# A change to a kernel

A Trainium2 kernel in raw Bass. Each change is traced through the code before it is run; then its result is given, and at the end why.

## The inputs

From the reference program:

~~~python
D_MODEL = 1024
BATCH = 1
SEQ = 2048
DEPTH = 1
DEC_BATCH = 1
DEC_SEQ = 64
PAST_LEN = 1024
CHUNK = 64
A_HEADS = 6
A_HEAD_DIM = 64
A_WIDTH = A_HEADS * A_HEAD_DIM
A_PAST_CHUNKS = 8
A_PAST_ROWS = A_PAST_CHUNKS * CHUNK
A_BAND = A_PAST_ROWS + CHUNK
A_REL_MIN = -(CHUNK - 1)
A_REL_MAX = 128
A_REL_SIZE = A_REL_MAX - A_REL_MIN + 1
ATT_SCALE = A_HEAD_DIM ** -0.5
B_HEADS = 6
B_HEAD_DIM = 64
B_WIDTH = B_HEADS * B_HEAD_DIM
B_GROUPS = 2
B_HPG = B_HEADS // B_GROUPS
B_STATE = 128
B_CONV = 4
B_CONV_DIM = B_WIDTH + 2 * B_GROUPS * B_STATE
SSD_CHUNK = 128
C_GROUPS = 4
C_GROUP_DIM = 64
C_WIDTH = C_GROUPS * C_GROUP_DIM
C_CHUNK = 128
D_MIX = A_WIDTH + B_WIDTH + C_WIDTH
IN_SIZES = (A_WIDTH, A_WIDTH, A_WIDTH, B_WIDTH, B_CONV_DIM, B_HEADS, C_WIDTH, C_WIDTH)
N_IN = 3 * A_WIDTH + B_WIDTH + B_CONV_DIM + B_HEADS + 2 * C_WIDTH
D_FF = 2816
FFN_CONV = 3
DN_ALPHA = (2 * DEPTH) ** 0.25
DN_BETA = (8 * DEPTH) ** -0.25
LN_EPS = 1e-5
RMS_EPS = 1e-5
~~~

The reference program's inputs, by name, type and shape:

~~~text
x_prompt: float32 [1, 2048, 1024]
x_sample: float32 [1, 64, 1024]
cache_attn_k: float32 [1, 1, 512, 6, 64]
cache_attn_v: float32 [1, 1, 512, 6, 64]
state_ssm: float32 [1, 1, 6, 64, 128]
state_ssm_conv: float32 [1, 1, 3, 896]
state_ffn_conv: float32 [1, 1, 2, 5632]
ln_in_g: float32 [1024]
ln_in_b: float32 [1024]
w_in: float32 [1, 1024, 2950]
attn_rel_bias: float32 [1, 6, 192]
ssm_conv_w: float32 [1, 4, 896]
ssm_conv_b: float32 [1, 896]
ssm_dt_bias: float32 [1, 6]
ssm_a_log: float32 [1, 6]
ssm_d: float32 [1, 6]
gmlp_w: float32 [1, 4, 128, 128]
gmlp_b: float32 [1, 4, 128]
mix_norm_g: float32 [1, 1024]
w_out: float32 [1, 1024, 1024]
ln1_g: float32 [1, 1024]
ln1_b: float32 [1, 1024]
ffn_w_in: float32 [1, 1024, 5632]
ffn_conv_w: float32 [1, 3, 5632]
ffn_conv_b: float32 [1, 5632]
ffn_w_out: float32 [1, 2816, 1024]
ln2_g: float32 [1, 1024]
ln2_b: float32 [1, 1024]
~~~

## The kernel

This version passes the check below. Parts that the changes do not touch are left out, as marked.

~~~python
from contextlib import ExitStack
import concourse.bass as bass
from concourse import mybir
F32 = mybir.dt.float32
F32R = mybir.dt.float32r
ALU = mybir.AluOpType
ACT = mybir.ActivationFunctionType
AX_X = mybir.AxisListType.X
P = 128
D = 1024
KD = D // P
SEQ = 2048
NSMP = 64
ROWS = SEQ + NSMP
NT = SEQ // P
# ... lines 16 to 24 left out
DFF = 2816
KF = DFF // P
# ... lines 27 to 34 left out
def wait_if(eng, sem, value):
    if not isinstance(value, int) or value > 0:
        eng.wait_ge(sem, value)
def alone(eng):
    eng.nop(nofuse=True)
def tile_rows(t):
    if isinstance(t, int):
        return slice(t * P, t * P + (NSMP if t == NT else P))
# ... lines 43 to 49 stand in the diff
        return self.ctx.enter_context(self.nc.sbuf_tensor(f"{self.stage}_{name}", shape, dt))
    def ps(self, name, shape):
        return self.ctx.enter_context(self.nc.psum_tensor(f"{self.stage}_{name}", shape, F32))
    def sem(self, name):
        return self.nc.alloc_semaphore(f"{self.stage}_{name}")
# ... lines 55 to 60 left out
def make_identity(pool, ident, zero_done, ident_done):
    pool.memset(ident[:], 0.0).then_inc(zero_done, 1)
    pool.wait_ge(zero_done, 1)
    pool.affine_select(out=ident[:], in_=ident[:], compare_op=ALU.not_equal, fill=1.0, base=0,
# ... lines 65 to 71 stand in the diff
        w_raw = m.sb("w_raw", [P, KD, NW])
        w_hi, w_lo = m.sb("w_hi", [P, KD, NW], F32R), m.sb("w_lo", [P, KD, NW], F32R)
# ... lines 74 to 84 left out
        w_hi_done, w_lo_done = m.sem("w_hi_done"), m.sem("w_lo_done")
# ... lines 86 to 95 left out
        def half(t):
            return t // 2
        def tiles(eng, step):
            step(0, 0, 0)
            step(1, 1, 0)
            with eng.Fori(1, 7) as i:
# ... lines 102 to 105 left out
        with nc.Block() as block:
            @block.sync
            def _(sp):
                sp.dma_start(x[:, 0, :], d["x_prompt"][0:P, :]).then_inc(first_x_loaded, 16)
                for k in range(KD):
# ... lines 111 to 113 left out
                    for (c, n), a in zip(cols, at):
                        sp.dma_start(w_raw[:, k, a:a + n], d["w_in"][k * P:(k + 1) * P, c:c + n]).then_inc(w_loaded[k], 16)
                def step(t, p, i):
                    n = n_rows(t)
                    sp.wait_ge(xr_done, t + 1)
                    alone(sp)
                    sp.dma_start(d["x_rows"][tile_rows(t), :], xr[:n, p, :]).then_inc(xr_stored[p], 16)
                    sp.wait_ge(hi_done, t + 1)
                    alone(sp)
                    sp.dma_start(d["xt_hi"][:, :, tile_rows(t)], xt_hi[:, p, :, :n].bitcast(F32)).then_inc(xt_stored[p], 16)
                    sp.wait_ge(lo_done, t + 1)
                    alone(sp)
                    sp.dma_start(d["xt_lo"][:, :, tile_rows(t)], xt_lo[:, p, :, :n].bitcast(F32)).then_inc(xt_stored[p], 16)
                    sp.wait_ge(vdt_done, t + 1)
                    alone(sp)
                    sp.dma_start(d["v_rows"][tile_rows(t), :], v_out[:n, p, :]).then_inc(y_stored[p], 16)
                    sp.dma_start(d["dt_rows"][tile_rows(t), :], dt_out[:n, p, :HEADS]).then_inc(y_stored[p], 16)
                    sp.wait_ge(act_out_done, t + 1)
                    alone(sp)
                    sp.dma_start(d["z_rows"][tile_rows(t), :], z_out[:n, p, :]).then_inc(y_stored[p], 16)
                    sp.dma_start(d["uv_rows"][tile_rows(t), :], uv_out[:n, p, :]).then_inc(y_stored[p], 16)
# ... lines 135 to 140 left out
            def _(pool):
# ... lines 142 to 147 left out
                pool.wait_ge(w_hi_done, 1)
                load_x(1, 1)
                def step(t, p, i):
                    if not isinstance(t, int) or t + 2 <= NT:
                        pool.wait_ge(xg_done, t + 1)
                        alone(pool)
                        load_x(t + 2, p)
                tiles(pool, step)
            @block.scalar
            def _(act):
                def weights_hi(ks):
                    for k in ks:
                        act.wait_ge(w_loaded[k], 64)
                        act.copy(w_hi[:, k, :], w_raw[:, k, :]).then_inc(w_hi_done, 1)
# ... lines 162 to 178 left out
                def step(t, p, i):
                    n = n_rows(t)
                    if not isinstance(t, int) or t + 1 <= NT:
                        hi(t + 1, 1 - p, i + p)
                    if not isinstance(t, int) or t + 2 <= NT:
                        root(t + 2)
                    act.wait_ge(y_done, t + 1)
                    if not (isinstance(t, int) and t < 2):
                        act.wait_ge(y_stored[p], 64 * i)
                    y = ps_y[:, p]
                    act.activation(z_out[:n, p, 0:128], y[:n, 0, AW:512], ACT.Silu)
                    act.activation(z_out[:n, p, 128:AW], y[:n, 1, 0:256], ACT.Silu)
                    act.activation(uv_out[:n, p, CW:], y[:n, 1, 256:512], ACT.Gelu_apprx_tanh)
                    act.activation(uv_out[:n, p, :CW], y[:n, 2, HEADS:HEADS + CW],
                                   ACT.Gelu_apprx_tanh).then_inc(act_out_done, 1)
                tiles(act, step)
            @block.vector
            def _(dve):
                def weights_lo(ks):
                    for k in ks:
                        dve.wait_ge(w_hi_done, k + 1)
                        dve.tensor_tensor(w_lo[:, k, :], w_raw[:, k, :], w_hi[:, k, :].bitcast(F32),
                                          ALU.subtract).then_inc(w_lo_done, 1)
                def norm(t, p, i):
# ... lines 203 to 211 left out
                    alone(dve)
# ... lines 213 to 239 left out
                def step(t, p, i):
                    n = n_rows(t)
                    if not isinstance(t, int) or t + 1 <= NT:
                        lo(t + 1, 1 - p)
                    if not isinstance(t, int) or t + 2 <= NT:
                        norm(t + 2, p, i + 1)
                    dve.wait_ge(y_done, t + 1)
                    dve.wait_ge(act_out_done, t + 1)
                    if not (isinstance(t, int) and t < 2):
                        dve.wait_ge(y_stored[p], 64 * i)
                    dve.tensor_copy(v_out[:n, p, :], ps_y[:n, p, 0, 0:AW])
                    dve.tensor_copy(dt_out[:n, p, :HEADS], ps_y[:n, p, 2, 0:HEADS]).then_inc(vdt_done, 1)
                tiles(dve, step)
            @block.tensor
            def _(pe):
# ... lines 255 to 263 left out
                def step(t, p, i):
                    n = n_rows(t)
                    first = isinstance(t, int) and t == 0
                    if not first and (not isinstance(t, int) or t + 1 <= NT):
                        turn(t + 1, 1 - p)
                    pe.wait_ge(lo_done, t + 1)
                    if not (isinstance(t, int) and t < 2):
                        pe.wait_ge(vdt_done, t - 1)
                    outs = [(ps_y[:n, p, b, 0:w], 512 * b, w) for b, w in enumerate((512, 512, HEADS + CW))]
                    def product(k, x):
                        out, a, w = x
                        return products(pe, out, xt_hi[:, p, k, :n], xt_lo[:, p, k, :n],
                                        w_hi[:, k, a:a + w], w_lo[:, k, a:a + w], k == 0, k == KD - 1)
                    if first:
                        for k in range(KD):
                            if k == 6:
                                turn(1, 1)
                            pe.wait_ge(w_lo_done, k + 1)
                            for x in outs:
                                last = product(k, x)
                    else:
                        for x in outs:
                            for k in range(KD):
                                last = product(k, x)
                    last.then_inc(y_done, 1)
# ... lines 289 to 295 stand in the diff
        NM = (2 * AW + XBC) // P
        NQK = 2 * AW // P
# ... lines 298 to 309 left out
        w_hi_done, w_lo_done = m.sem("w_hi_done"), m.sem("w_lo_done")
# ... lines 311 to 319 left out
        def width(g):
            return ROWS - NG * GN if isinstance(g, int) and g == NG else GN
        def gcols(g):
            if isinstance(g, int):
                return slice(g * GN, g * GN + width(g))
            return bass.ds(g * GN, GN)
        def groups(eng, step):
            step(0, 0, 0)
            step(1, 1, 0)
            with eng.Fori(1, NG // 2) as i:
                step(2 * i, 0, i)
                step(2 * i + 1, 1, i)
            step(NG, 0, NG // 2)
        def scale(j):
            return HD ** -0.5 if j < NQK // 2 else 1.0
        def tail(g):
            return isinstance(g, int) and g == NG
        def xbc_count(g, j):
            return (NXBC + 1 - j % 2) // 2 * g + j // 2
        with nc.Block() as block:
            @block.sync
            def _(sp):
                for k in range(KD):
                    if k in (1, 3):
                        ks = slice(0, KD // 2) if k == 1 else slice(KD // 2, KD)
                        for part, to in (("xt_hi", xt_hi), ("xt_lo", xt_lo)):
                            sp.dma_start(to[:, 0, ks, :].bitcast(F32), d[part][:, ks, 0:GN]).then_inc(first_xt_loaded[k // 2], 16)
                    if k >= 4:
                        sp.wait_ge(w_hi_done, k - 3)
                        sp.wait_ge(w_lo_done, k - 3)
                    rows = slice(k * P, (k + 1) * P)
                    sp.dma_start(w_raw[:, k % 4, 0:2 * AW], d["w_in"][rows, 0:2 * AW]).then_inc(w_loaded[k % 4], 16)
                    sp.dma_start(w_raw[:, k % 4, 2 * AW:], d["w_in"][rows, X0:X0 + XBC]).then_inc(w_loaded[k % 4], 16)
                def step(g, p, i):
                    n = width(g)
                    for j in range(NQK):
                        sp.wait_ge(qk_lo_done, NQK * g + j + 1)
                        alone(sp)
                        rows = slice(j * P, (j + 1) * P)
                        sp.dma_start(d["qk_hi"][rows, gcols(g)], qk_hi[:, j % 2, :n].bitcast(F32)).then_inc(qk_stored[j % 2], 16)
                        sp.dma_start(d["qk_lo"][rows, gcols(g)], qk_lo[:, j % 2, :n].bitcast(F32)).then_inc(qk_stored[j % 2], 16)
                    for j in range(NXBC):
                        sp.wait_ge(silu_done, NXBC * g + j + 1)
                        alone(sp)
                        sp.dma_start(d["xbc_t"][:, j, gcols(g)], conv_out[:, j % 2, :n]).then_inc(xbc_stored[j % 2], 16)
                groups(sp, step)
                sp.wait_ge(conv_done, NXBC * (NG + 1))
# ... lines 367 to 371 left out
                for p in range(2):
                    sp.wait_ge(qk_stored[p], 32 * (NQK // 2) * (NG + 1))
                    sp.wait_ge(xbc_stored[p], 16 * xbc_count(NG + 1, p))
            @block.gpsimd
            def _(pool):
# ... lines 377 to 388 left out
                pool.wait_ge(w_hi_done, KD - 1)
# ... lines 390 to 399 left out
                def step(g, p, i):
                    if not isinstance(g, int) or g + 2 <= NG:
                        pool.wait_ge(y_done, NM * (g + 1))
                        load_xt(g + 2, p)
# ... lines 404 to 410 left out
            def _(act):
                for k in range(KD):
                    act.wait_ge(w_loaded[k % 4], 32 * (k // 4 + 1))
                    act.copy(w_hi[:, k, :], w_raw[:, k % 4, :]).then_inc(w_hi_done, 1)
# ... lines 415 to 444 left out
            def _(dve):
                for k in range(KD):
                    dve.wait_ge(w_hi_done, k + 1)
                    dve.tensor_tensor(w_lo[:, k, :], w_raw[:, k % 4, :], w_hi[:, k, :].bitcast(F32),
                                      ALU.subtract).then_inc(w_lo_done, 1)
                dve.wait_ge(small_loaded, 128)
                dve.wait_ge(halo_zeroed, 1)
                def step(g, p, i):
                    n = width(g)
                    for j in range(NQK):
# ... lines 455 to 457 left out
                        alone(dve)
# ... lines 459 to 489 left out
            def _(pe):
                def step(g, p, i):
# ... lines 492 to 494 left out
                    def product(j, k):
                        c = slice(j * P, (j + 1) * P)
# ... lines 497 to 501 left out
                    if first:
                        for k in range(KD):
                            if k % (KD // 2) == 0:
                                pe.wait_ge(first_xt_loaded[k // (KD // 2)], 32)
                            pe.wait_ge(w_lo_done, k + 1)
# ... lines 507 to 517 left out
class Band:
# ... lines 519 to 531 left out
    def key_cols(self, c, n):
        if self.smp:
            return slice(c, c + n) if c < CACHE else slice(SEQ + c - CACHE, SEQ + c - CACHE + n)
        at = self.first() * P + c
# ... lines 536 to 542 stand in the diff
        bias, bias_up = m.sb("bias", [P, HEADS, WIN]), m.sb("bias_up", [P, HEADS, WIN])
        ident, flip, ident_r = m.sb("ident", [P, P]), m.sb("flip", [P, P]), m.sb("ident_r", [P, HD], F32R)
# ... lines 545 to 550 left out
        NFIRST, REST = 3, 512
# ... lines 552 to 567 left out
        def tiles(eng, step, before_last=None):
# ... lines 569 to 572 left out
            with eng.Fori(LOOP0 // 2, LOOP1 // 2) as i:
# ... lines 574 to 580 left out
        def heads(eng, step, before_last=None):
            def tile_step(before, cur, after, p):
                for h in range(HEADS):
                    prev = (cur, p, h - 1) if h else (before, 1 - p, HEADS - 1) if before else None
                    nxt, nxt2 = [(cur, p, x) if x < HEADS else (after, 1 - p, x - HEADS) if after else None
                                 for x in (h + 1, h + 2)]
                    step(prev, (cur, p, h), nxt, nxt2)
            tiles(eng, tile_step, before_last)
        def tile_count(b, p, each, ahead=0):
            return each * (b.t // 2 + ahead) if isinstance(b.t, int) else each // 2 * (b.t - p) + each * ahead
        with nc.Block() as block:
            @block.sync
            def _(sp):
                toeplitz = bass.AP(d["rel_ext"].tensor, 0, [[1, P], [WIN + P, HEADS], [1, WIN]])
                sp.dma_start(bias_up[:], toeplitz).then_inc(bias_loaded, 16)
                by_head = {name: d[name].rearrange("(h f) c -> f h c", f=HD) for name in ("qk_hi", "qk_lo")}
                def load(b, p):
# ... lines 598 to 600 left out
                    for part, at in (("qk_hi", 0), ("qk_lo", HD)):
                        dst = q_smp[at:at + HD, :, :] if b.smp else q[at:at + HD, p, :, :]
                        sp.dma_start(dst.bitcast(F32), by_head[part][:, 0:HEADS, cols]).then_inc(done, 16)
                    for part, k_part in (("qk_hi", k_hi), ("qk_lo", k_lo)):
                        for at in (0, HD):
                            sp.dma_start(k_part[at:at + HD, :, cols].bitcast(F32), by_head[part][:, HEADS:, cols]).then_inc(done, 16)
                    blk = slice(b.t, b.t + 1) if isinstance(b.t, int) else bass.ds(b.t, 1)
                    sp.dma_start(v[:n, blk, :], d["v_rows"][cols, :].rearrange("(a p) w -> p a w", a=1)).then_inc(done, 16)
                load(Band(0), 0)
                def step(before, cur, after, p):
                    if after is not None:
                        wait_if(sp, s_done, HEADS * cur.t)
                        alone(sp) if not isinstance(cur.t, int) else None
                        load(after, 1 - p)
# ... lines 615 to 643 left out
                def step(before, cur, after, p):
                    if before is not None:
                        store_o(before, 1 - p)
# ... lines 647 to 698 left out
                def step(prev, cur, nxt, nxt2):
                    if nxt2:
                        add_bias(nxt2)
                    take_rest(cur)
                    if prev:
                        normalise(prev)
# ... lines 705 to 737 left out
                def step(prev, cur, nxt, nxt2):
                    if nxt:
                        exp(nxt)
                    take_pt(cur)
# ... lines 742 to 747 left out
            def _(pe):
# ... lines 749 to 773 left out
                def turn(x):
# ... lines 775 to 778 left out
                    for k in range(b.nb):
                        w = b.block_rows(k)
                        at = k * P if k < NFIRST else REST + (k - NFIRST) * P
# ... lines 782 to 784 left out
                        last = pe.transpose(ps_t[:w, at:at + b.nq], s[:b.nq, h % 3, k * P:k * P + w],
                                            ident[:b.nq, :b.nq])
                    last.then_inc(turned if b.nb <= NFIRST else rest_turned, 1)
                def out(x):
# ... lines 789 to 794 left out
                    for k in range(b.nb):
                        w = b.block_rows(k)
                        blk = b.block(k)
                        blk = blk if isinstance(blk, int) else bass.ds(blk, 1)
# ... lines 799 to 805 left out
                def step(prev, cur, nxt, nxt2):
                    if nxt2:
                        score(nxt2)
                    turn(cur)
                    if prev:
                        out(prev)
# ... lines 812 to 825 left out
                for b in range(5):
                    n = P if b < 4 else NSMP
                    dst = ps_s[:n, b // 2, (b % 2) * 512:(b % 2) * 512 + AW] if b < 4 else ps_t[:n, 0:AW]
                    cols = slice(SEQ - CACHE + b * P, SEQ - CACHE + b * P + n)
                    for h in range(HEADS):
                        c = slice(h * HD, (h + 1) * HD)
                        pe.matmul(dst[:, c], k_hi[:, h, cols], ident_r[:], start=True, stop=False)
                        last = pe.matmul(dst[:, c], k_lo[:, h, cols], ident_r[:], start=False, stop=True)
# ... lines 834 to 840 stand in the diff
        e, w2, num, den = m.sb("e", [P, NC_, HEADS]), m.sb("w2", [P, NC_, HEADS]), m.sb("num", [P, NC_, HEADS]), m.sb("den", [P, NC_, HEADS])
        dta, ncum, ecum, dts, etot = (m.sb("dta", [P, NC_, HEADS]), m.sb("ncum", [P, NC_, HEADS]), m.sb("ecum", [P, NC_, HEADS]),
# ... lines 843 to 871 left out
        def chunks(eng, step):
            for t in range(4):
                step(t, t, t % 2, 0)
            with eng.Fori(1, 3) as i:
# ... lines 876 to 879 left out
        def col(t):
            return slice(t, t + 1) if isinstance(t, int) else bass.ds(t, 1)
# ... lines 882 to 885 left out
        with nc.Block() as block:
            @block.sync
            def _(sp):
# ... lines 889 to 903 left out
                def step(t, b, p, i):
                    n = n_rows(t)
                    sp.wait_ge(oc_done, t + 1)
                    alone(sp)
                    sp.dma_start(d["mixed"][tile_rows(t), 2 * AW:], oc[:n, p, :]).then_inc(o_stored[p], 16)
                    sp.wait_ge(ob_done, t + 1)
                    alone(sp)
                    sp.dma_start(d["mixed"][tile_rows(t), AW:2 * AW], ob[:n, p, :]).then_inc(o_stored[p], 16)
                    if not isinstance(t, int) or t + 4 <= NT:
                        load(t + 4, b)
# ... lines 914 to 948 left out
                def step(t, b, p, i):
                    if not isinstance(t, int) or t + 1 <= NT:
                        scale(t + 1, 1 - p)
                    back(t, b, p, i)
# ... lines 953 to 979 left out
                def step(t, b, p, i):
                    if not isinstance(t, int) or t + 1 <= NT:
                        front(t + 1, 1 - p)
# ... lines 983 to 987 left out
            def _(dve):
# ... lines 989 to 1058 left out
                def step(t, b, p, i):
                    n = n_rows(t)
                    more = not isinstance(t, int) or t + 1 <= NT
# ... lines 1062 to 1079 left out
                    for g in range(CG):
                        c = slice(g * 64, g * 64 + 64)
# ... lines 1082 to 1089 left out
            def _(pe):
# ... lines 1091 to 1121 left out
                def step(t, b, p, i):
                    n = n_rows(t)
                    more = not isinstance(t, int) or t + 1 <= NT
                    if more:
# ... lines 1126 to 1128 left out
                    for g in range(2):
                        c = slice(3 * g * HD, 3 * (g + 1) * HD)
# ... lines 1131 to 1133 left out
                    for g in range(2):
                        c = slice(3 * g * HD, 3 * (g + 1) * HD)
# ... lines 1136 to 1139 left out
                    for h in range(HEADS):
                        c = slice(h * HD, (h + 1) * HD)
                        last = pe.matmul(ps_diag[:n, c], mix[:n, p, h, :n], xdt[:n, p, c], start=True, stop=True)
                    last.then_inc(diag_done, 1)
                    if more:
# ... lines 1145 to 1159 left out
                    last.then_inc(fin_turned, 1)
                chunks(pe, step)
# ... lines 1162 to 1168 stand in the diff
        g_mix, g_ln, b_ln = m.sb("g_mix", [P, D]), m.sb("g_ln", [P, D]), m.sb("b_ln", [P, D])
        mx, x, y = m.sb("mx", [P, 2, D]), m.sb("x", [P, 2, D]), m.sb("y", [P, 2, D])
# ... lines 1171 to 1178 left out
        w_hi_done, w_lo_done, vec_loaded, g_mix_loaded = m.sem("w_hi_done"), m.sem("w_lo_done"), m.sem("vec_loaded"), m.sem("g_mix_loaded")
# ... lines 1180 to 1189 left out
        def tiles(eng, step):
            step(0, 0, 0)
            step(1, 1, 0)
            with eng.Fori(1, 7) as i:
# ... lines 1194 to 1201 left out
        with nc.Block() as block:
            @block.sync
            def _(sp):
                def load_mx(t, p):
# ... lines 1206 to 1208 left out
                    alone(sp) if not early(t) else None
                    sp.dma_start(mx[:n, p, :], d["mixed"][tile_rows(t), :]).then_inc(mx_loaded[p], 16)
                def load_x(t, p):
# ... lines 1212 to 1214 left out
                    alone(sp) if not early(t) else None
# ... lines 1216 to 1222 left out
                def step(t, p, i):
                    if exists(t, 2):
                        load_mx(t + 2, p)
                    if exists(t, 2):
                        load_x(t + 2, p)
                tiles(sp, step)
                rows = slice(SEQ, ROWS)
# ... lines 1230 to 1237 left out
            def _(pool):
# ... lines 1239 to 1242 left out
                def store_yt(t, p):
                    n = n_rows(t)
                    pool.wait_ge(y_hi_done, t + 1)
                    alone(pool)
                    pool.dma_start(d["x1t_hi"][:, :, tile_rows(t)], yt_hi[:, p, :, :n].bitcast(F32)).then_inc(yt_stored[p], 16)
                    pool.wait_ge(y_lo_done, t + 1)
                    alone(pool)
                    pool.dma_start(d["x1t_lo"][:, :, tile_rows(t)], yt_lo[:, p, :, :n].bitcast(F32)).then_inc(yt_stored[p], 16)
                def step(t, p, i):
                    n = n_rows(t)
                    if not (isinstance(t, int) and t == NT):
                        pool.wait_ge(y_done, t + 1)
                        alone(pool)
                        pool.dma_start(d["x1_rows"][tile_rows(t), :], y[:n, p, :]).then_inc(y_stored[p], 16)
                    if not (isinstance(t, int) and t == 0):
                        store_yt(t - 1, 1 - p)
# ... lines 1259 to 1263 left out
            def _(act):
# ... lines 1265 to 1284 left out
                def weights_hi(ks):
                    for k in ks:
                        act.wait_ge(w_loaded[k], 16)
                        act.copy(w_hi[:, k, :], w_raw[:, k, :]).then_inc(w_hi_done, 1)
# ... lines 1289 to 1294 left out
                def step(t, p, i):
                    n = n_rows(t)
                    if exists(t, 1):
                        hi_m(t + 1, 1 - p)
                    if exists(t, 2):
                        squares(t + 2, p, i + 1)
                    act.wait_ge(var_done, t + 1)
                    act.activation(sd[:n, 1:2], sd[:n, 0:1], ACT.Sqrt).then_inc(sd_done, 1)
                    if not (isinstance(t, int) and t == 0):
                        hi_y(t - 1, 1 - p, i - 1 + p)
# ... lines 1305 to 1307 left out
            def _(dve):
# ... lines 1309 to 1332 left out
                def weights_lo(ks):
                    for k in ks:
                        dve.wait_ge(w_hi_done, k + 1)
                        dve.tensor_tensor(w_lo[:, k, :], w_raw[:, k, :], w_hi[:, k, :].bitcast(F32),
                                          ALU.subtract).then_inc(w_lo_done, 1)
# ... lines 1338 to 1343 left out
                def step(t, p, i):
# ... lines 1345 to 1361 left out
                    alone(dve)
# ... lines 1363 to 1380 left out
            def _(pe):
# ... lines 1382 to 1397 left out
                def step(t, p, i):
# ... lines 1399 to 1408 left out
                    if first:
                        for k in range(KD):
                            if k == 6:
                                turn_m(1, 1)
                            pe.wait_ge(w_lo_done, k + 1)
# ... lines 1414 to 1422 left out
                tiles(pe, step)
# ... lines 1424 to 1430 stand in the diff
        REST = SEQ - (NG - 1) * GW
        LASTW = REST + NSMP
        U = 2 * NG
        MT = 2 * KF
# ... lines 1435 to 1439 left out
        conv = m.sb("conv", [P, 2, GW])
        gate, h = m.sb("gate", [P, NG, GW]), m.sb("h", [P, 2, GW])
# ... lines 1442 to 1446 left out
        xt_loaded = [m.sem(f"xt_loaded{g}") for g in range(NG)]
        second_xt_loaded = m.sem("second_xt_loaded")
        w_loaded = [m.sem("w_loaded0"), m.sem("w_loaded1")]
        w_hi_done, w_lo_done = m.sem("w_hi_done"), m.sem("w_lo_done")
        mm_done, smp_done, tap0_done, smp_in_done, tap1_done, conv_done, gate_done, h_done = (
            m.sem("mm_done"), m.sem("smp_done"), m.sem("tap0_done"), m.sem("smp_in_done"), m.sem("tap1_done"), m.sem("conv_done"),
            m.sem("gate_done"), m.sem("h_done"))
# ... lines 1454 to 1462 stand in the diff
            return 2 * g + half if isinstance(j, int) and j == 0 else NG * half + g
        def split_next(j, v):
            if isinstance(j, int) and j == 0:
                return {U - 2: 0, U - 1: 1}.get(v)
            return {NG: 0, U - 1: 1}.get(v)
        def one(a, m_):
            return a[:, m_:m_ + 1] if isinstance(m_, int) else a[:, bass.ds(m_, 1)]
        def gwidth(g):
            return LASTW if g == NG - 1 else GW
        def stored_before(j, g):
            return ((NG + 1) // 2 if g % 2 == 0 else NG // 2) * j + g // 2
        with nc.Block() as block:
# ... lines 1475 to 1481 stand in the diff
                    for part, to in (("x1t_hi", xt_hi), ("x1t_lo", xt_lo)):
                        sp.dma_start(to[:, ks, H:H + GW].bitcast(F32), d[part][:, ks, 0:GW]).then_inc(done, 16)
                def load_xt(g):
                    c = slice(g * GW, g * GW + gwidth(g))
                    to = slice(H + g * GW, H + g * GW + gwidth(g))
# ... lines 1487 to 1493 left out
                load_w(0, 0)
                load_first_xt(slice(0, KD // 2), xt_loaded[0])
                load_first_xt(slice(KD // 2, KD), second_xt_loaded)
# ... lines 1497 to 1515 stand in the diff
                sp.wait_ge(states_stored, 32)
            @block.gpsimd
            def _(pool):
# ... lines 1519 to 1541 stand in the diff
                    act.wait_ge(w_loaded[half], 16 * (j + 1))
                    if isinstance(j, int) and j == 1:
                        act.wait_ge(mm_done, place(0, half, NG - 1) + 1)
                    else:
                        wait_if(act, mm_done, U * (j - 1) + NG * (half + 1))
                    act.copy(w_hi[:, half], w_raw[:, half]).then_inc(w_hi_done, 1)
                split_hi(0, 0)
                act.wait_ge(vec_turned, 1)
# ... lines 1550 to 1556 stand in the diff
                        mt = j + half * KF
                        n = REST if g == NG - 1 else GW
                        act.wait_ge(mm_done, u + 1)
                        if isinstance(j, int) and j == 0:
                            wait_if(act, (gate_done, h_done)[half], g)
                        else:
                            if v < 2:
                                act.wait_ge(h_done, NG * j)
                            if v >= NG + 2:
                                act.wait_ge(h_done, NG * j + v - NG - 1)
                            if 2 <= v < NG + 2:
                                act.wait_ge(gate_done, NG * j + v - 1)
                        if g == NG - 1:
                            act.copy(smp[:, half, H:], ps_y[:, v % 8, H + REST:H + LASTW])
                            last2 = ps_y[:, v % 8, REST:REST + 2 * NSMP].rearrange("p (a b) -> p a b", b=NSMP)[:, :, 0:2]
                            act.copy(one_state(mt), last2).then_inc(smp_done, 1)
                        alone(act)
                        act.activation(conv[:, v % 2, :n], ps_y[:, v % 8, 0:n], ACT.Identity,
                                       bias=one(vecs[:, 3, :], mt), scale=one(vecs[:, 0, :], mt)).then_inc(tap0_done, 1)
                        if half == 0:
# ... lines 1577 to 1597 stand in the diff
            @block.vector
            def _(dve):
                def split_lo(j, half):
                    dve.wait_ge(w_hi_done, 2 * j + half + 1)
                    dve.tensor_tensor(w_lo[:, half], w_raw[:, half], w_hi[:, half].bitcast(F32), ALU.subtract).then_inc(w_lo_done, 1)
# ... lines 1603 to 1605 left out
                def step(j, more):
                    for v in range(U):
                        half, g = group(j, v)
                        u = U * j + v
                        mt = j + half * KF
                        n = REST if g == NG - 1 else GW
# ... lines 1612 to 1614 left out
                        if g == NG - 1:
                            dve.wait_ge(smp_done, 2 * j + half + 1)
                            s = smp[:, half]
                            m_ = slice(mt, mt + 1) if isinstance(mt, int) else bass.ds(mt, 1)
                            dve.tensor_copy(s[:, 0:H], vecs[:, 4:6, m_].rearrange("p a b -> p (a b)")).then_inc(smp_in_done, 1)
                            dve.wait_ge(smp_in_done, 4 * (2 * j + half) + 1)
                            cs = c[:, REST:LASTW]
                            dve.tensor_scalar(cs, s[:, 0:NSMP], w0, b, ALU.mult, ALU.add).then_inc(smp_in_done, 1)
                            dve.wait_ge(smp_in_done, 4 * (2 * j + half) + 2)
                            dve.scalar_tensor_tensor(out=cs, in0=s[:, 1:1 + NSMP], scalar=w1, in1=cs, op0=ALU.mult,
                                                     op1=ALU.add).then_inc(smp_in_done, 1)
                            dve.wait_ge(smp_in_done, 4 * (2 * j + half) + 3)
# ... lines 1627 to 1630 left out
                        dve.wait_ge(tap1_done, u + 1)
                        dve.scalar_tensor_tensor(out=c[:, :n], in0=y[:, 2:2 + n], scalar=w2, in1=c[:, :n], op0=ALU.mult,
# ... lines 1633 to 1642 stand in the diff
                pe.wait_ge(vec_loaded, 64)
                for e in range(3):
                    last = pe.transpose(ps_y[:, 0, 2 * MT * e:2 * MT * (e + 1)], vec_rows[:, e, :], ident[0:2 * MT, 0:2 * MT])
# ... lines 1646 to 1652 stand in the diff
                            pe.wait_ge(xt_loaded[g], 32)
                        if g == 0:
                            pe.wait_ge(w_lo_done, 2 * j + half + 1)
                        wait_if(pe, conv_done, U * j + v - 1)
                        n = H + gwidth(g)
                        for k in range(KD):
                            if isinstance(j, int) and j == 0 and v == 0 and k == KD // 2:
                                pe.wait_ge(second_xt_loaded, 32)
                            last = products(pe, ps_y[:, v % 8, :n], w_hi[:, half, k, :], w_lo[:, half, k, :],
                                            xt_hi[:, k, g * GW:g * GW + n], xt_lo[:, k, g * GW:g * GW + n],
                                            k == 0, k == KD - 1)
                        last.then_inc(mm_done, 1)
                pairs(pe, step)
                pe.wait_ge(conv_done, U * KF)
                for e in range(2):
                    last = pe.transpose(ps_y[0:2 * MT, 0, e * P:(e + 1) * P],
                                        states[:, 2 * e:2 * e + 2, :].rearrange("p a b -> p (a b)"), ident[:])
# ... lines 1670 to 1676 stand in the diff
        w_hi, w_lo = m.sb("w_hi", [P, KF, D], F32R), m.sb("w_lo", [P, KF, D], F32R)
        h_raw = m.sb("h_raw", [P, RING, PK, P])
# ... lines 1679 to 1685 left out
        w_hi_done, w_lo_done, vec_loaded = m.sem("w_hi_done"), m.sem("w_lo_done"), m.sem("vec_loaded")
# ... lines 1687 to 1693 left out
        def tiles(eng, step):
            step(2, 0, 1)
            step(3, 1, 1)
            with eng.Fori(2, NT // 2) as i:
# ... lines 1698 to 1702 left out
        class Piece:
# ... lines 1704 to 1718 left out
        with nc.Block() as block:
            @block.sync
            def _(sp):
                def load_w(k):
                    if k >= NRAW:
                        sp.wait_ge(w_hi_done, k - NRAW + 1)
                        sp.wait_ge(w_lo_done, k - NRAW + 1)
                    sp.dma_start(raw[:, k % NRAW, :], d["ffn_w_out"][k * P:(k + 1) * P, :]).then_inc(w_loaded[k % NRAW], 16)
                def load_piece(t, c):
                    x = Piece(t, c)
                    wait_if(sp, h_lo_done, x.number - 2)
                    alone(sp) if not isinstance(t, int) else None
                    sp.dma_start(h_raw[:, x.slot, :, :x.n], d["h_t"][:, PK * c:PK * (c + 1), tile_rows(t)]).then_inc(h_loaded[x.slot], 16)
                def load_x(t, p):
                    sp.dma_start(y[:n_rows(t), p, :], d["x1_rows"][tile_rows(t), :]).then_inc(x_loaded[p], 16)
                for k in range(2):
                    load_w(k)
                for c in range(NPC):
                    load_piece(0, c)
                    load_piece(1, c)
                    for k in range(PK * (c + 1), min(PK * (c + 2), KF)):
                        load_w(k)
                sp.wait_ge(w_lo_done, KF)
# ... lines 1742 to 1745 left out
                def step(t, p, i):
                    for c in range(NPC):
                        load_piece(t, c)
                        if c == 8:
                            sp.wait_ge(y_stored[p], 16 * i)
                            alone(sp)
                            load_x(t, p)
                tiles(sp, step)
            @block.gpsimd
            def _(pool):
                def store(t, p):
                    n = n_rows(t)
                    pool.wait_ge(y_done, t + 1)
                    alone(pool)
# ... lines 1760 to 1764 left out
                def step(t, p, i):
                    store(t - 1, 1 - p)
# ... lines 1767 to 1771 left out
            def _(act):
# ... lines 1773 to 1776 left out
                for ks, pieces in first_pieces():
                    for k in ks:
                        act.wait_ge(w_loaded[k % NRAW], 16 * (k // NRAW + 1))
                        act.copy(w_hi[:, k, :], raw[:, k % NRAW, :]).then_inc(w_hi_done, 1)
                    for x in pieces:
                        hi(x)
                def step(t, p, i):
                    for c in range(NPC):
                        hi(Piece(t, c))
                        if c == 1 and is_tile(t, 2):
                            root(0)
                        if c == 4:
                            root(t - 1)
# ... lines 1790 to 1796 left out
            def _(dve):
# ... lines 1798 to 1828 left out
                for ks, pieces in first_pieces():
                    for k in ks:
                        dve.wait_ge(w_hi_done, k + 1)
                        dve.tensor_tensor(w_lo[:, k, :], raw[:, k % NRAW, :], w_hi[:, k, :].bitcast(F32),
                                          ALU.subtract).then_inc(w_lo_done, 1)
                    for x in pieces:
                        lo(x)
                def step(t, p, i):
                    for c in range(NPC):
                        lo(Piece(t, c))
                        if is_tile(t, 2) and c == 0:
                            norm(0, 0, 0)
                        if is_tile(t, 2) and c == 1:
                            finish(0, 0)
                        if c == 2:
                            norm(t - 1, 1 - p, i - 1 + p)
                        if c == 5:
                            finish(t - 1, 1 - p)
# ... lines 1847 to 1850 left out
            def _(pe):
# ... lines 1852 to 1859 left out
                for ks, pieces in first_pieces():
                    pe.wait_ge(w_lo_done, ks[-1] + 1)
                    for t, x in enumerate(pieces):
                        multiply(x, 2 + t)
                def step(t, p, i):
                    if not (isinstance(t, int) and t < 4):
                        pe.wait_ge(sum_done, t - 1)
                    for c in range(NPC):
                        multiply(Piece(t, c), p)
# ... lines 1869 to 1911 left out
~~~

## The check

Each version is built for the chip and then run in the instruction-level simulator with its race detector on. The run must end, and the outputs must be finite and agree with the reference within bounds. A version can fail by a data race, a semaphore race, a deadlock, NaN or inf, wrong values, a read of memory that it has not written, or a refusal by the build. The simulator fills memory that was never written with NaN and refuses most reads of bytes that still belong to an earlier tile. The race detector takes semaphore waits and drains, with what follows from them, as order. Queue order serves between TensorE's matmuls and transposes, except in the row-tile case below; on another engine it does not order a compute instruction's write after an earlier compute instruction's read, whatever the distance. It also counts as data races, when nothing orders them, two engines on one PSUM bank and 32-partition quadrant, reads included; two matmuls from different row tiles of one tiling mode into one bank and quadrant; and two Pool instructions in which different Q7 cores both read or both write the same 16 partitions, the cores being counted from each operand's start partition. A wait on an engine's compute instruction covers its earlier compute instructions. Most reads of SBUF or PSUM bytes last written under another tensor's name are refused, padding included.

## Change 1, to the kernel above

~~~diff
--- before.py
+++ after.py
@@ -43,7 +43,7 @@
     return bass.ds(t * P, P)
 def n_rows(t):
     return NSMP if isinstance(t, int) and t == NT else P
-class Stage:
+class Place:
     def __init__(self, nc, ctx, stage):
         self.nc, self.ctx, self.stage = nc, ctx, stage
     def sb(self, name, shape, dt=F32):
@@ -65,7 +65,7 @@
                        pattern=[[-1, P]], channel_multiplier=1).then_inc(ident_done, 1)
 def project_rows(nc, d):
     with nc.cleanup_on_exit(), ExitStack() as ctx:
-        m = Stage(nc, ctx, "pr")
+        m = Place(nc, ctx, "pr")
         cols = [(V0, 512), (V0 + 512, 256), (G0, CW), (DT0, HEADS + CW)]
         at = [0, 512, 768, 1024]
         NW = 1024 + HEADS + CW
@@ -289,7 +289,7 @@
                 tiles(pe, step)
 def project_features(nc, d):
     with nc.cleanup_on_exit(), ExitStack() as ctx:
-        m = Stage(nc, ctx, "pf")
+        m = Place(nc, ctx, "pf")
         GN = 304
         NG = ROWS // GN
         TAIL = SEQ - NG * GN
@@ -536,7 +536,7 @@
         return slice(at, at + n) if isinstance(at, int) else bass.ds(at, n)
 def attention(nc, d):
     with nc.cleanup_on_exit(), ExitStack() as ctx:
-        m = Stage(nc, ctx, "at")
+        m = Place(nc, ctx, "at")
         k_hi, k_lo, v = m.sb("k_hi", [P, HEADS, ROWS], F32R), m.sb("k_lo", [P, HEADS, ROWS], F32R), m.sb("v", [P, NT + 1, AW])
         q, q_smp = m.sb("q", [P, 2, HEADS, P], F32R), m.sb("q_smp", [P, HEADS, NSMP], F32R)
         cache = m.sb("cache", [P, 4, HEADS, 2, HD])
@@ -834,7 +834,7 @@
                     last.then_inc(rows_turned, 1)
 def ssd_and_gmlp(nc, d):
     with nc.cleanup_on_exit(), ExitStack() as ctx:
-        m = Stage(nc, ctx, "sg")
+        m = Place(nc, ctx, "sg")
         NC_ = NT + 1
         ident, upper, ones = m.sb("ident", [P, P]), m.sb("upper", [P, P]), m.sb("ones", [P, P])
         dt = m.sb("dt", [P, NC_, HEADS])
@@ -1162,7 +1162,7 @@
                 turn_state(NT + 3)
 def mix_out(nc, d):
     with nc.cleanup_on_exit(), ExitStack() as ctx:
-        m = Stage(nc, ctx, "mo")
+        m = Place(nc, ctx, "mo")
         segs = [(0, AW), (AW, AW), (2 * AW, CW)]
         w_raw = m.sb("w_raw", [P, KD, D])
         w_hi, w_lo = m.sb("w_hi", [P, KD, D], F32R), m.sb("w_lo", [P, KD, D], F32R)
@@ -1424,7 +1424,7 @@
                 turn_y(NT, 0)
 def ffn_up(nc, d):
     with nc.cleanup_on_exit(), ExitStack() as ctx:
-        m = Stage(nc, ctx, "fu")
+        m = Place(nc, ctx, "fu")
         H = 2
         GW = 424
         NG = -(-ROWS // GW)
@@ -1454,9 +1454,10 @@
         h_stored = [m.sem("h_stored0"), m.sem("h_stored1")]
         states_turned, states_done, states_stored = m.sem("states_turned"), m.sem("states_done"), m.sem("states_stored")
         def pairs(eng, step):
-            step(0)
-            with eng.Fori(1, KF) as j:
-                step(j)
+            step(0, True)
+            with eng.Fori(1, KF - 1) as j:
+                step(j, True)
+            step(KF - 1, False)
         def group(j, v):
             return (v % 2, v // 2) if isinstance(j, int) and j == 0 else (v // NG, v % NG)
         def place(j, half, g):
@@ -1475,7 +1476,7 @@
             @block.sync
             def _(sp):
                 def load_w(j, half):
-                    c = (j * P if isinstance(j, int) else j * P) + half * DFF
+                    c = j * P + half * DFF
                     cols = slice(c, c + P) if isinstance(c, int) else bass.ds(c, P)
                     sp.dma_start(w_raw[:, half], d["ffn_w_in"][:, cols].rearrange("(k p) c -> p k c", p=P)).then_inc(w_loaded[half], 16)
                 def load_first_xt(ks, done):
@@ -1497,19 +1498,21 @@
                 load_w(0, 1)
                 for g in range(1, NG):
                     load_xt(g)
-                def step(j):
-                    if isinstance(j, int):
-                        for half in range(2):
-                            sp.wait_ge(w_hi_done, half + 1)
-                            sp.wait_ge(w_lo_done, half + 1)
-                            load_w(j + 1, half)
-                step(0)
-                with sp.Fori(1, KF - 1) as j:
-                    for half in range(2):
+                def step(j, more):
+                    for half in range(2 if more else 0):
                         sp.wait_ge(w_hi_done, 2 * j + half + 1)
                         sp.wait_ge(w_lo_done, 2 * j + half + 1)
                         alone(sp)
                         load_w(j + 1, half)
+                    for g in range(NG):
+                        sp.wait_ge(h_done, NG * j + g + 1)
+                        alone(sp)
+                        k = slice(j, j + 1) if isinstance(j, int) else bass.ds(j, 1)
+                        sp.dma_start(d["h_t"][:, k, g * GW:g * GW + gwidth(g)].rearrange("p a c -> p (a c)"),
+                                     h[:, g % 2, :gwidth(g)]).then_inc(h_stored[g % 2], 16)
+                pairs(sp, step)
+                sp.wait_ge(h_stored[0], 16 * stored_before(KF, 0))
+                sp.wait_ge(h_stored[1], 16 * stored_before(KF, 1))
                 sp.wait_ge(states_done, 2)
                 sp.dma_start(d["prompt_ffn_conv"].rearrange("c (m p) -> (c m) p", p=P), states_t[:, 0, :]).then_inc(states_stored, 16)
                 sp.dma_start(d["sample_ffn_conv"].rearrange("c (m p) -> (c m) p", p=P), states_t[:, 1, :]).then_inc(states_stored, 16)
@@ -1519,23 +1522,16 @@
                 pool.memset(xt_hi[:, :, 0:H].bitcast(F32), 0.0)
                 pool.memset(xt_lo[:, :, 0:H].bitcast(F32), 0.0).then_inc(edge_done, 1)
                 make_identity(pool, ident, zero_done, ident_done)
-                def step(j):
+                def step(j, more):
                     for g in range(NG):
                         n = gwidth(g)
                         v = place(j, 1, g)
                         pool.wait_ge(conv_done, U * j + v + 1)
                         pool.wait_ge(gate_done, NG * j + g + 1)
-                        if not (isinstance(j, int) and g < 2):
+                        if not (isinstance(j, int) and j == 0 and g < 2):
                             pool.wait_ge(h_stored[g % 2], 16 * stored_before(j, g))
                         pool.tensor_tensor(h[:, g % 2, :n], conv[:, v % 2, :n], gate[:, g, :n], ALU.mult).then_inc(h_done, 1)
-                        pool.wait_ge(h_done, NG * j + g + 1)
-                        alone(pool)
-                        k = slice(j, j + 1) if isinstance(j, int) else bass.ds(j, 1)
-                        pool.dma_start(d["h_t"][:, k, g * GW:g * GW + n].rearrange("p a c -> p (a c)"),
-                                       h[:, g % 2, :n]).then_inc(h_stored[g % 2], 16)
                 pairs(pool, step)
-                pool.wait_ge(h_stored[0], 16 * stored_before(KF, 0))
-                pool.wait_ge(h_stored[1], 16 * stored_before(KF, 1))
             @block.scalar
             def _(act):
                 def split_hi(j, half):
@@ -1550,7 +1546,7 @@
                 act.copy(vecs[:].rearrange("p a b -> p (a b)"), ps_y[:, 0, 0:6 * MT]).then_inc(vec_done, 1)
                 act.wait_ge(vec_done, 1)
                 split_hi(0, 1)
-                def step(j):
+                def step(j, more):
                     for v in range(U):
                         half, g = group(j, v)
                         u = U * j + v
@@ -1577,21 +1573,12 @@
                             act.wait_ge(conv_done, u + 1)
                             wait_if(act, h_done, NG * (j - 1) + g + 1)
                             act.activation(gate[:, g, :gwidth(g)], conv[:, v % 2, :gwidth(g)], ACT.Silu).then_inc(gate_done, 1)
-                        if split_next(j, v) is not None:
-                            nxt(j, split_next(j, v))
+                        if more and split_next(j, v) is not None:
+                            split_hi(j + 1, split_next(j, v))
                 def one_state(mt):
                     a = states[:, :, mt:mt + 1] if isinstance(mt, int) else states[:, :, bass.ds(mt, 1)]
                     return a.rearrange("p (x y) b -> p x (y b)", x=2)
-                def nxt(j, half):
-                    if peel[0]:
-                        return
-                    split_hi(j + 1, half)
-                peel = [False]
-                step(0)
-                with act.Fori(1, KF - 1) as j:
-                    step(j)
-                peel[0] = True
-                step(KF - 1)
+                pairs(act, step)
                 act.wait_ge(states_turned, 1)
                 act.copy(states_t[:, 0, :], ps_y[0:2 * MT, 0, 0:P]).then_inc(states_done, 1)
                 act.copy(states_t[:, 1, :], ps_y[0:2 * MT, 0, P:2 * P]).then_inc(states_done, 1)
@@ -1633,10 +1620,7 @@
                                                  op1=ALU.add).then_inc(conv_done, 1)
                         if more and split_next(j, v) is not None:
                             split_lo(j + 1, split_next(j, v))
-                step(0, True)
-                with dve.Fori(1, KF - 1) as j:
-                    step(j, True)
-                step(KF - 1, False)
+                pairs(dve, step)
             @block.tensor
             def _(pe):
                 pe.wait_ge(ident_done, 1)
@@ -1646,7 +1630,7 @@
                 last.then_inc(vec_turned, 1)
                 pe.wait_ge(vec_done, 1)
                 pe.wait_ge(edge_done, 1)
-                def step(j):
+                def step(j, more):
                     for v in range(U):
                         half, g = group(j, v)
                         if isinstance(j, int) and j == 0 and half == 0:
@@ -1670,7 +1654,7 @@
                 last.then_inc(states_turned, 1)
 def ffn_down(nc, d):
     with nc.cleanup_on_exit(), ExitStack() as ctx:
-        m = Stage(nc, ctx, "fd")
+        m = Place(nc, ctx, "fd")
         PK = 2
         NPC = KF // PK
         RING = 4
~~~

### Trace

Step 1. The hunks in order.
- `class Stage` becomes `class Place`, and seven constructor calls (pr, pf, at, sg, mo, fu, fd) follow.
- `pairs` in `ffn_up` becomes step(0, True), Fori(1, KF-1) with True, step(KF-1, False).
- `load_w`: `c` is simplified to `j * P + half * DFF`.
- SP: one `step(j, more)` does the weight loads for j+1 and then five stores of `h` to `d["h_t"]`; the final `h_stored` waits move here.
- Pool: it loses the store, the `h_done` self-wait, the nop and the final waits; the slot guard becomes `j == 0 and g < 2`.
- ACT: `nxt` and `peel` go, and `split_hi(j + 1, ...)` is called under `more`.
- DVE calls `pairs`; PE's `step` takes `more`.

Step 2. Names. Does `Place` collide with `place(j, half, g)`? The case differs, and the function is local to `ffn_up`. All seven stage functions appear in the diff with the new name. Whether an unprinted line names `Stage` cannot be seen, and no printed one does. `nxt` and `peel` were local to the ACT block, whose whole use of them is in the hunk.

Step 3. Constants. GW = 424 and NG = ceil(2112/424) = 5, so U = 10; KF = 22. REST = 2048 - 1696 = 352, LASTW = 416, and 1696 + 416 = 2112 covers the rows exactly. `gwidth(4)` = 416 fits in the 424 columns of `h`.

Step 4. Trip coverage. All engines now run j = 0, 1..20 and 21.
- PE and Pool formerly ran 1..21 in the loop, so 21 becomes a Python int for them.
- Does an int 21 fall into a branch meant for 0? `group` and `place` test `j == 0`; PE's xt waits test `j == 0 and half == 0`, and its second-xt wait tests `j == 0 and v == 0`.
- Pool's old guard `isinstance(j, int) and g < 2` would have skipped the wait at 21; the new guard adds `j == 0`.
- ACT's first branch tests `j == 0`, and it already ran 21 as an int. `split_hi` with int j = 1 is reached only from step 0; 22 is never reached, because `more` is False.

Step 5. `h`, read after write. Pool increments `h_done` once per `tensor_tensor`, so the product of (j, g) makes it 5j+g+1. SP executes `sp.wait_ge(h_done, NG * j + g + 1)` before the DMA. At j=0, g=0 it waits for 1; at j=10, g=3 for 54; at j=21, g=4 for 110, which is the last value. The increment is attached to the producing instruction. The Trainium skill's GPSIMD page says that completion requires all eight cores and landed writes, so the wait covers the whole tile.

Step 6. `h`, write after read. Parity 0 gets three stores a step (g = 0, 2, 4) and parity 1 gets two. `stored_before(j, g)` gives 3j + g//2 or 2j + g//2.
- (0, 2): Pool waits for 16 on `h_stored[0]`, the store of (0, 0).
- (1, 0): 48, which includes the store of (0, 4).
- (10, 3): 16*21 = 336 on parity 1, namely 20 stores from ten trips plus (10, 1).
- (21, 4): 16*65 = 1040.
Only (0, 0) and (0, 1) go without a wait, and both slots are then fresh.

Step 7. Two DMAs in flight on one semaphore? The store of (j, 2) needs its product, which Pool issued after waiting for the full count of (j, 0). So at most one store per parity is in flight, and a partial count from a later DMA cannot meet an earlier wait. The final SP waits are 16*66 = 1056 and 16*44 = 704, matching 22*3 and 22*2 stores.

Step 8. The waits removed from Pool. `pool.wait_ge(h_done, ...)` served Pool's own DMA. Could two products now conflict? Neighbours write different halves of `h`; the same half returns only through product, `h_done`, SP store, `h_stored`, Pool wait. Both start at partition 0, so each core keeps its own partitions. ACT's protection of `conv` and `gate` rests on its own `h_done` waits, which are unchanged.

Step 9. Can SP's new order deadlock? In trip j, SP must pass `w_hi_done` and `w_lo_done` >= 2j+2 before the stores of trip j, and it must have issued every store of j-1 before loading the weights of j+1.
- j = 0: both splits need w(0, 0) and w(0, 1), loaded before `pairs`. PE's v = 1 also needs `w_lo_done` 2, whose place before DVE's step lies in unprinted lines. SP then loads w(1, 0) and w(1, 1), and the stores follow as products finish. ACT's `split_hi(1, 0)` at v = 8 finds its load already issued.
- Middle trip, j = 10: ACT needs w(11, 0) at v = 5. SP issues that load after the store of (9, 4), which needs `h_done` 50. ACT at v < 2 already waits for `h_done` 50, so this demands nothing later. `w_hi_done` 22 and `w_lo_done` 22 come from the splits at v = 9 of trip 9, whose load w(10, 1) SP issued at the head of trip 9.
- ACT at v = 9 of trip 9 needs `h_done` 45+3 = 48, the product for g = 2, which needs the store of (9, 0). SP issues that store after `w_lo_done` 20, met at the end of trip 8.
- j = 21: `range(0)` gives no load, and five stores run.
Every dependency points backwards; no cycle forms.

Step 10. Overwriting `w_raw`. The loads still wait for both halves of the split, `w_hi_done` and `w_lo_done` at 2j+half+1: 1 and 2 at j = 0, 21 and 22 at j = 10. Step 0 adds a nop only. `w_loaded[half]` grows by 16 per j, and ACT waits for 16*(j+1); load j+1 follows the wait on split j, so increments stay separated.

Step 11. Legality of the moved DMA. It copies fp32 SBUF to DRAM without cast, accumulate or transpose, so SP may issue it; the skill's DMA page ties only cast and accumulate to GpSimd. The destination's element run is contiguous over 424 or 416 columns, 128 descriptor rows, far below 65,535 per engine. `bass.ds(j, 1)` with SP's loop variable has the form of `load_w`'s dynamic columns, with `alone(sp)` before it.

Step 12. Stage end. SP waits for both `h_stored` totals, so `d["h_t"]` has landed before SP leaves the block; it also waited for `h_done` 110, covering Pool's last product. The state stores keep their `states_done` and `states_stored` waits.

Step 13. Weighing. The riskiest new access is SP's read of `h[:, g % 2]`, closed by `sp.wait_ge(h_done, NG * j + g + 1)` one way and Pool's `h_stored` wait the other. The riskiest ordering, stores placed between weight loads, only waits on things ACT itself requires first. A pass is expected; the residual doubt is in unprinted lines.

Verdict before the run: it passes the check (chance of passing: 92 in 100).

### Result

The version passed the check.

## Why change 1 passed

A near version failed with a data race:

~~~text
RaceCondition: Single-core race (core 0)
WRITE(fu_h) without proper synchronization with prior op READ(fu_h) that updates fu_h_stored0 to 1008, but this WRITE only waited on fu_h_stored0 >= 992 since its last clear or decrement (169 increments before that are not counted). The prior op is SDMA packets on HWDGE queue of SP (qSPDynamicHW) engines 0,1,2,3,4,5,6,7,8,9,10,11,12,13,14,15 (#738 on engine 0).
[cut]
~~~

From that version to this one:

~~~diff
--- before.py
+++ after.py
@@ -1529,5 +1529,5 @@
                         pool.wait_ge(conv_done, U * j + v + 1)
                         pool.wait_ge(gate_done, NG * j + g + 1)
-                        if not (isinstance(j, int) and g < 2):
+                        if not (isinstance(j, int) and j == 0 and g < 2):
                             pool.wait_ge(h_stored[g % 2], 16 * stored_before(j, g))
                         pool.tensor_tensor(h[:, g % 2, :n], conv[:, v % 2, :n], gate[:, g, :n], ALU.mult).then_inc(h_done, 1)
~~~

The easiest place to break is Pool's slot guard. `pairs` now peels the last trip as `step(KF - 1, False)`, so `j` is the Python int 21 there. `if not (isinstance(j, int) and j == 0 and g < 2):` still waits at (21, 0) for 16 * `stored_before(21, 0)` = 16 * 63 = 1008 on `h_stored[0]`, and at (21, 1) for 16 * 42 = 672 on `h_stored[1]`.

The near version lacked `j == 0`, so it skipped both. The last parity-0 wait was then the one at (20, 4), 16 * 62 = 992. The store of (20, 4) takes the count to 1008. The message gives exactly these figures: the prior read of `fu_h` updates `fu_h_stored0` to 1008, while the write waited only on 992, and the read is on SP's queue. It does not print the trip; the figures fit only the write at (21, 0). Parity 1 is likely the same hazard, though the printed text names only the first.

The rule comes from the message and the check: a compute instruction's write after a DMA read must be ordered after that DMA's completion, here by a wait on its semaphore. The Trainium skill's DMA page agrees that only the full increment shows completion. The opposite direction is closed by `sp.wait_ge(h_done, NG * j + g + 1)`.

The trace in hindsight. Step 4 decided it: it noticed that 21 becomes an int and that the old guard would have skipped the wait there; step 6 recounted the surviving waits. The figures 54, 110, 48, 336, 1040, 1056, 704 and 22 recount correctly. One side remark is false: step 8, "Neighbours write different halves of `h`". With NG = 5, the products (j, 4) and (j+1, 0) are neighbours and both write `h[:, 0]`, and (20, 4) followed by (21, 0) is the very pair on which the near version failed. The chain through `h_done`, the SP store and the `h_stored` wait, which step 8 names next, covers that pair too, so its conclusion stands. Step 9 left the place of DVE's second split before trip 0 to unprinted lines, and step 2 left other uses of `Stage` to them. The pass settles both doubts for the build and the simulator, along with the deadlock question; a chip run is not run.

To carry over. When a loop trip is peeled into a Python int, recheck each `isinstance(j, int)` test that was meant for trip 0, and recount the slot waits of the peeled trip against the last store of the trip before it.
